# A change to a kernel

A Trainium2 kernel in raw Bass for eight cores. Each change is traced through the code before it is run; then its result is given, and at the end why.

## The inputs

From the reference program:

~~~python
D_MODEL = 1024
BATCH = 1
SEQ = 1024
DEPTH = 1
N_META = 16
HEAD_DIM = 64
CONV_WIDTH = D_MODEL // 4
CONV_HEADS = CONV_WIDTH // HEAD_DIM
CONV_K = 3
POOL_WIDTH = D_MODEL // 4
POOL_WINDOWS = (2, 4, 8, 16)
N_POOL_GROUPS = len(POOL_WINDOWS)
PG = POOL_WIDTH // N_POOL_GROUPS
ATTN_WIDTH = D_MODEL // 2
ATTN_HEADS = ATTN_WIDTH // HEAD_DIM
MIX_WIDTH = CONV_WIDTH + POOL_WIDTH + ATTN_WIDTH
IN_WIDTH = 3 * CONV_WIDTH + POOL_WIDTH + 3 * ATTN_WIDTH
D_FF = 4 * D_MODEL
Q_BLOCK = 128
EPS = 1e-6
SPLITS = (CONV_WIDTH, 2 * CONV_WIDTH, 3 * CONV_WIDTH,
          3 * CONV_WIDTH + POOL_WIDTH,
          3 * CONV_WIDTH + POOL_WIDTH + ATTN_WIDTH,
          3 * CONV_WIDTH + POOL_WIDTH + 2 * ATTN_WIDTH)
kernel_name = "hybrid_conv_pool_stickbreak_trunk"
_drawn_inputs = setup_inputs
def setup_inputs(seed: int = 0) -> dict:
    key = jax.random.key(seed)
    ks = jax.random.split(key, 12)
    f32 = jnp.float32
    nrm = lambda k, s: jax.random.normal(k, s, f32)
    return {
        "x": nrm(ks[0], (BATCH, SEQ, D_MODEL)),
        "meta_tokens": nrm(ks[1], (N_META, D_MODEL)),
        "g_mix": 1.0 + 0.02 * nrm(ks[2], (DEPTH, D_MODEL)),
        "w_in": nrm(ks[3], (DEPTH, D_MODEL, IN_WIDTH)) * D_MODEL ** -0.5,
        "w_conv": nrm(ks[4], (DEPTH, CONV_K, CONV_WIDTH)) * CONV_K ** -0.5,
        "w_pool": nrm(ks[5], (DEPTH, N_POOL_GROUPS, PG, PG)) * PG ** -0.5,
        "pool_scale": 1.0 + 0.02 * nrm(ks[6], (DEPTH, POOL_WIDTH)),
        "w_out": nrm(ks[7], (DEPTH, MIX_WIDTH, D_MODEL)) * MIX_WIDTH ** -0.5,
        "g_mlp": 1.0 + 0.02 * nrm(ks[8], (DEPTH, D_MODEL)),
        "w_up": nrm(ks[9], (DEPTH, D_MODEL, D_FF)) * D_MODEL ** -0.5,
        "w_down": nrm(ks[10], (DEPTH, D_FF, D_MODEL)) * D_FF ** -0.5,
        "g_final": 1.0 + 0.02 * nrm(ks[11], (D_MODEL,)),
    }
def setup_inputs(seed=0):
    import zlib
    import numpy as np
    out = dict(_drawn_inputs(seed))
    spreads = {}
    factors = {'meta_tokens': 2.744,
     'g_mix': 2.988,
     'pool_scale': 31.506,
     'g_mlp': 13.403,
     'g_final': 7.973}
    for name, (base, spread) in spreads.items():
        noise = np.random.default_rng([zlib.crc32(name.encode()), seed]).standard_normal(out[name].shape)
        drawn = base * np.exp(spread * noise) if base else spread * noise
        out[name] = __import__('jax').numpy.asarray(drawn.astype(out[name].dtype))
    for name, factor in factors.items():
        out[name] = (out[name] * factor).astype(out[name].dtype)
    return out
~~~

## The kernel

This version passes the check below. Parts that the changes do not touch are left out, as marked.

~~~python
from contextlib import ExitStack
import concourse.bass as bass
from concourse import mybir
F32 = mybir.dt.float32
F32R = mybir.dt.float32r
BF16 = mybir.dt.bfloat16
ALU = mybir.AluOpType
AXIS = mybir.AxisListType
ACT = mybir.ActivationFunctionType
P = 128
BANK = 512
EPS = 1e-6
CORES = 8
D, SEQ, N_META, D_FF = 1024, 1024, 16, 4096
HD, CONV, POOL, ATTN = 64, 256, 256, 512
WINDOWS = (2, 4, 8, 16)
MASKED = -float(2 ** 40)
KT = D // P
LP = N_META + SEQ
NB = SEQ // P
OWN = P // NB
HALO = 2 * OWN
PAIRS = ATTN // P
PW = 2 * P
Z_BANKS = (2, 3, 4, 7)
Z_RING = len(Z_BANKS)
Y_BANK = 5
OUT_BANKS = (6, 1)
UP_BANKS = (0, 7, 2)
TURN_BANKS = (3, 4)
H_BANKS = (3, 2, 4, 5)
SUM_BANKS = (5, 6)
V_CHUNKS = 4
Q_AT = V_CHUNKS
POOL_AT = Q_AT + PAIRS
K_AT = POOL_AT + 2
CONV_UNITS = [("cc", 0), ("cx", 0), ("cb", 0), ("cc", 1), ("cx", 1), ("cb", 1)]
CONV_AT = K_AT + PAIRS
OUT_AT = CONV_AT + len(CONV_UNITS)
DEEP_AT = OUT_AT + 3
MLP_AT = OUT_AT + KT
FG = D_FF // BANK
MLP = [("up", f, j) for j0 in (0, 2) for f in (0, 1) for j in (j0, j0 + 1)] + [("up", 2, j) for j in range(4)]
for _f in range(3, FG):
    MLP += [("down", _f - 3, j) for j in range(4)] + [("up", _f, j) for j in range(4)]
MLP += [("down", _f, j) for _f in range(FG - 3, FG) for j in range(4)]
CHUNKS = MLP_AT + len(MLP)
CW = 1024
WHOLE_KEYS = 3
K_SPLIT = N_META + P * WHOLE_KEYS
Q_WHOLE = PW - 2 * OWN * WHOLE_KEYS
HEAD_X = 272
HEAD_G = BANK + HEAD_X
HEAD_W = HEAD_G + D // P
ROW_RING = 4
ROW_OWN, ROW_META, ROWS = NB, NB + 1, NB + 2
G_MIX, G_MLP, SCALE, TAPS, NVEC = 0, 8, 16, 18, 24
def chunk_of(kind, f, j):
    return MLP_AT + MLP.index((kind, f, j))
def trunk(nc, head_in, xt, x_rows, vecs, w_pool, g_final, w_all, out):
    cursor = [-(-nc.sbuf_base // 64) * 64]
    def region(size):
        start = cursor[0]
        cursor[0] += -(-size // 32) * 32
        return start
    def at(name, shape, dt, offset):
        return nc.alloc_sbuf_tensor_at(name, shape, dt, offset=offset)
    XT = region(2 * KT * LP * 4)
    VR = region((NB + 1) * ATTN * 4)
    KR = region(2 * PAIRS * LP * 4)
    QR = region(2 * PAIRS * PW * 4)
    AR = region(2 * V_CHUNKS * CW * 4)
    RB = region(LP * 4)
    KF = region(2 * K_SPLIT * 4)
    RING = region(3 * 2 * CW * 4)
    RAW = region(4 * CW * 4)
    HI_LO = 2 * CW * 4
    RING_B = 3
    RING_C = 7
    FEAT = XT + RING_C * HI_LO
# ... lines 81 to 86 left out
    KHALF = 2 * LP * 4
    x_pack = at("x_pack", [P, 2, KT, P], F32R, KR + 2 * KHALF)
    META_LO = 32
# ... lines 90 to 95 left out
    Q_AT_END = KR + 3 * KHALF + 2 * K_SPLIT * 4 + (LP - K_SPLIT) * 4
# ... lines 97 to 119 left out
    mt_hi = at("mt_hi", [P, 2, BANK], F32R, o + 16384)
    mt_lo = at("mt_lo", [P, 2, BANK], F32R, o + 20480)
    g_final_b = at("g_final_b", [P, D], F32, o + 24576)
    o_sum = at("o_sum", [P, D], F32, o + 28672)
    h = at("h", [P, D], F32, VR)
    junk = at("junk", [P, D], F32, VR + 4096)
    o_buf = at("o_buf", [P, D], F32, VR + 8192)
    o_gain = at("o_gain", [P, D], F32, VR + 12288)
# ... lines 128 to 147 left out
    EXTRA = region(3 * CW * 4)
# ... lines 149 to 151 left out
    RING_DEEP = len(ring_deep)
    def const(name, shape, dt):
        n = 1
        for s in shape[1:]:
            n *= s
        return at(name, shape, dt, region(n * (2 if dt == BF16 else 4)))
# ... lines 158 to 168 left out
    stats = const("stats", [P, 16], F32)
    assert cursor[0] <= nc.sbuf_usable_end, (cursor[0], nc.sbuf_usable_end)
    H_SPLITS = range(MLP_AT, MLP_AT + 6)
    RAW_AT = DEEP_AT + 1
    RAW_RING = (11, 12, 13, 14, 0, 1, 2, 3)
    RAW_DEEP = (4, 5, 6, 11, 12, 13, 14, 0, 1, 2, 7, 8, 9, 10, 3)
    def raw_slot(n):
        if n < POOL_AT:
            return n % 4
        return RAW_RING[(n - POOL_AT) % len(RAW_RING)] if n < RAW_AT else RAW_DEEP[(n - RAW_AT) % len(RAW_DEEP)]
    def raw_before(n):
        return max((i for i in range(n) if raw_slot(i) == raw_slot(n)), default=None)
    def loaded(n):
        return 16 * sum(raw_slot(i) == raw_slot(n) for i in range(n + 1))
    def parts(n):
        if n < V_CHUNKS:
            return tuple(w[:, 2 * n:2 * n + 2, :].rearrange("p k n -> p (k n)") for w in (wv_hi, wv_lo))
        hi, lo = ring_b[n % RING_B] if n < DEEP_AT else ring_deep[(n - DEEP_AT) % RING_DEEP]
        return hi[:], lo[:]
    K_CUTS = [(0, K_SPLIT), (K_SPLIT, 320), (K_SPLIT + 320, 320)]
    ROW_CUTS = [(5, N_META, BANK), (6, N_META + BANK, BANK), (7, 0, N_META)]
    K_UNITS = [("k", p, c) for p in range(PAIRS) for c in range(3)]
    UNITS = [("pool", 0), ("pool", 1)] + K_UNITS[:2] + [("map", 0)] + K_UNITS[2:] + CONV_UNITS
    UNIT_ATTN = UNITS.index(("k", 2, 0))
    UNIT_CONV = UNITS.index(("cc", 0))
    X_PARTS = [(0, 0, HEAD_X), (0, HEAD_X, 256), (0, HEAD_X + 256, LP - HEAD_X - 256)] + [(1, 0, LP - BANK), (1, LP - BANK, BANK)]
    X_PARTS += [(k, 0, LP) for k in range(2, KT)]
    FIRST = sum(k == 0 for k, _, _ in X_PARTS)
    WARM_STEPS = 10
    def value_raw(k):
        return head[:, 0:ATTN] if k == 0 else raw[k // 2][:, (k % 2) * ATTN:(k % 2 + 1) * ATTN]
    def x_part(i):
        k, c0, w = X_PARTS[i]
        return head[:, ATTN:ATTN + w] if i == 0 else x_raw[:, k, c0:c0 + w]
    def x_gain(k):
        return head[:, HEAD_G + k:HEAD_G + k + 1]
    TILES = [(7, 6, 5), (4,), (3,), (2,), (1,), (0,), (-1,)]
    NT = len(TILES)
    SLOTS = 2 * NT
    WHOLE_FROM = NT
    def first(b):
        return max(b, 0)
    def width(b):
        return PW - 2 * OWN * first(b)
    def rows(b):
        return P if b >= 0 else N_META
    def keys(b):
        return slice(N_META + P * b, N_META + P * (b + 1)) if b >= 0 else slice(0, N_META)
    def offset(t, b):
        return sum(2 * width(i) for i in TILES[t % NT] if i > b)
    def cols(t):
        return sum(2 * width(i) for i in TILES[t % NT])
    def trows(t):
        return rows(TILES[t % NT][-1])
    def piece(view, t, b, a):
        o = offset(t, b) + a * width(b)
        return view[0:rows(b), o:o + width(b)]
    def both(view, t, b):
        o = offset(t, b)
        return view[0:rows(b), o:o + 2 * width(b)].rearrange("p (a n) -> p a n", a=2)
    STEPS = [(u, k) for u in range(UNIT_ATTN, len(UNITS)) for k in range(KT)]
    SHARES = {-1: 12, 0: 12, 1: 12, 2: 12, 3: 8, 4: 8, 5: 8, 6: 8, 7: 8, 8: 8}
    OUT_SLOTS = {0: 10, 1: 11, 2: 12, 3: 13}
    def steps_in(s):
        begin = sum(n for i, n in SHARES.items() if i < s)
        return STEPS[begin:begin + SHARES.get(s, 0)]
    def units_in(s):
        return [u for u, k in steps_in(s) if k == KT - 1]
    def out_in(s):
        return [k for k, i in OUT_SLOTS.items() if i == s]
    def chunk_unit(u):
        kind, i = UNITS[u][:2]
        return {"pool": POOL_AT, "k": K_AT}[kind] + i if kind in ("pool", "k") else CONV_AT + u - UNIT_CONV
    def halved(u):
        return UNITS[u][0] == "k" and UNITS[u][2] == 0
    def k_rank(u):
        return sum(halved(i) for i in range(u))
    def last_unit(n):
        return max(u for u in range(len(UNITS)) if UNITS[u][0] != "map" and chunk_unit(u) == n)
    def splits_after(u):
        return [n for n in range(POOL_AT + RING_B, DEEP_AT) if last_unit(n - RING_B) == u]
    EARLY_SPLITS = {11: (0, 1), 12: (2, 3), 13: (4,)}
    def splits_in(s):
        return ([n for u in units_in(s - 1) for n in splits_after(u)] + [DEEP_AT + i for i in EARLY_SPLITS.get(s, ())])
    SPLITS = list(range(Q_AT, POOL_AT + RING_B)) + [n for u in range(UNIT_ATTN) for n in splits_after(u)]
    SPLITS += [n for s in range(SLOTS) for n in splits_in(s)] + list(range(H_SPLITS[0], CHUNKS))
    assert sorted(SPLITS) == list(range(Q_AT, CHUNKS))
    def split_rank(n):
        return SPLITS.index(n) + 1
    def quarter(i):
        return slice((i % 2) * PW, (i % 2 + 1) * PW)
    AHEAD = 4
    LAST_TURN = chunk_of("up", FG - 1, 3) + AHEAD + 4
    UP_END = {chunk_of("up", f, 3): f for f in range(FG)}
    with ExitStack() as ctx:
        psum = ctx.enter_context(nc.psum_tensor("psum", [P, 8, BANK], F32))
        def sem(name):
            return ctx.enter_context(nc.semaphore(name))
# ... lines 267 to 273 left out
        hi_done, lo_done, out_used, mlp_used = sem("hi_done"), sem("lo_done"), sem("out_used"), sem("mlp_used")
# ... lines 275 to 279 left out
        v_ready, v_saved = sem("v_ready"), sem("v_saved")
        q_part, q_saved, q_turned, q_hi_made, q_lo_made, q_tail_made = (
            sem("q_part"), sem("q_saved"), sem("q_turned"), sem("q_hi_made"), sem("q_lo_made"), sem("q_tail_made"))
        proj_ready, proj_free, k_hi_made, k_lo_made = sem("proj_ready"), sem("proj_free"), sem("k_hi_made"), sem("k_lo_made")
        pooled_made, mixed_split = sem("pooled_made"), sem("mixed_split")
        z_ready, abs_made, exp_made, ln_made, sp_made, sp_split = (
            sem("z_ready"), sem("abs_made"), sem("exp_made"), sem("ln_made"), sem("sp_made"), sem("sp_split"))
        later_zero, later_added, sp_hi_made = sem("later_zero"), sem("later_added"), sem("sp_hi_made")
        l_hi_made, l_lo_made = sem("l_hi_made"), sem("l_lo_made")
        s_ready, a_made, a_used = sem("s_ready"), sem("a_made"), sem("a_used")
        y_hi_made, y_lo_made = sem("y_hi_made"), sem("y_lo_made")
        part_ready, h_added, h_turned, hf_made, ht_hi_made, ht_lo_made = (
            sem("part_ready"), sem("h_added"), sem("h_turned"), sem("hf_made"), sem("ht_hi_made"), sem("ht_lo_made"))
        up_ready, relu_made, m_squared, m_turned, mt_hi_made, mt_lo_made = (
            sem("up_ready"), sem("relu_made"), sem("m_squared"), sem("m_turned"), sem("mt_hi_made"), sem("mt_lo_made"))
        ss2_made, sum_ready, o_summed, ms3_made, sd3_made, r3_made, gained, stored = (
            sem("ss2_made"), sem("sum_ready"), sem("o_summed"), sem("ms3_made"), sem("sd3_made"), sem("r3_made"),
            sem("gained"), sem("stored"))
        o_made = [sem("o_made0"), sem("o_made1")]
        def used(n):
            if n < POOL_AT:
                return q_part, n - Q_AT + 1
            if n < OUT_AT:
                return proj_ready, last_unit(n) + 1
            if n < MLP_AT - 2:
                return out_used, n - OUT_AT + 1
            if n < MLP_AT:
                return part_ready, 2
            kind, f, j = MLP[n - MLP_AT]
            if kind == "up" and j == 3:
                return up_ready, f + 1
            return mlp_used, sum(MLP[i][0] == "down" or MLP[i][2] < 3 for i in range(n - MLP_AT + 1))
        block = ctx.enter_context(nc.Block())
        @block.sync
        def _(sp_eng):
            def load_chunk(n):
                before = raw_before(n)
                if before is not None and before < V_CHUNKS:
                    sp_eng.wait_ge(wv_lo_done, 2 * before + 2)
                elif before is not None:
                    sp_eng.wait_ge(lo_done, split_rank(before))
                elif raw_slot(n) == 14:
                    sp_eng.wait_ge(v_ready, NB + 1)
                elif 4 <= raw_slot(n) < 11:
                    sp_eng.wait_ge(z_ready, NT if raw_slot(n) < 7 else SLOTS)
                sp_eng.dma_start(raw[raw_slot(n)][:], w_all[n]).then_inc(raw_loaded[raw_slot(n)], 16)
            def load_x(i):
                k, c0, w = X_PARTS[i]
                sp_eng.dma_start(x_raw[:, k, c0:c0 + w], xt[:, k, c0:c0 + w]).then_inc(x_loaded[i], 16)
            def load_row(i):
                if i >= ROW_RING:
                    sp_eng.wait_ge(sq_made, i - ROW_RING + 1)
                n = N_META if i == ROW_META else P
                sp_eng.dma_start(row[i % ROW_RING][0:n, :], x_rows[i, 0:n, :]).then_inc(row_loaded[i % ROW_RING], 16)
            sp_eng.dma_start(head[:], head_in).then_inc(head_loaded, 16)
            for i in range(1, FIRST):
                load_x(i)
            sp_eng.dma_start(raw[0][:, ATTN:CW], w_all[0, :, ATTN:CW]).then_inc(raw_loaded[0], 16)
            sp_eng.wait_ge(head_loaded, 16)
            load_x(FIRST)
            load_x(FIRST + 1)
            sp_eng.wait_ge(x_loaded[FIRST - 1], 16)
            for j in range(1, V_CHUNKS):
                load_chunk(j)
                if j == 1:
                    sp_eng.wait_ge(x_loaded[FIRST + 1], 16)
                load_x(FIRST + 2 * j)
                load_x(FIRST + 2 * j + 1)
            sp_eng.dma_start(vec[:], vecs).then_inc(vec_loaded, 16)
            sp_eng.wait_ge(consts_made, 1)
            for g in range(len(WINDOWS)):
                r = (g % 2) * HD
                sp_eng.dma_start(pool_w[r:r + HD, g // 2, r:r + HD], w_pool[g]).then_inc(map_loaded, 16)
            for i in range(ROW_RING):
                load_row(i)
            for n in range(Q_AT, CHUNKS):
                load_chunk(n)
                if n == Q_AT:
                    for i in range(ROW_RING, ROWS):
                        load_row(i)
                if n == MLP_AT - 1:
                    sp_eng.wait_ge(proj_free, len(UNITS))
                    sp_eng.dma_start(x_tok[:], x_rows[ROW_OWN]).then_inc(x_tok_loaded, 16)
                if n == MLP_AT + 24:
                    sp_eng.wait_ge(y_lo_made, 4)
                    sp_eng.dma_start(g_final_b[:], g_final.partition_broadcast(P)).then_inc(g_final_loaded, 16)
            for n in range(2):
                sp_eng.wait_ge(o_made[n], 1)
                sp_eng.dma_start(out[:, n * BANK:(n + 1) * BANK], o_buf[:, n * BANK:(n + 1) * BANK]).then_inc(stored, 16)
            sp_eng.wait_ge(stored, 32)
        @block.gpsimd
        def _(pool):
            steps = [0]
            def link(ins):
                steps[0] += 1
                ins.then_inc(pool_step, 1)
                pool.wait_ge(pool_step, steps[0])
            nc.gpsimd.memset(pool_w[:], 0.0).then_inc(consts_made, 1)
            link(nc.gpsimd.memset(ones[:], 1.0))
            for eye in (ident, ident_bf):
                link(nc.gpsimd.memset(eye[:], 0.0))
                nc.gpsimd.affine_select(out=eye[:], in_=eye[:], compare_op=ALU.not_equal, fill=1.0, base=0,
                                        pattern=[[-1, P]], channel_multiplier=1).then_inc(consts_made, 1)
            link(nc.gpsimd.memset(mask_bf[:], 0.0))
            for j in range(4):
                nc.gpsimd.affine_select(out=mask_bf[:, j, :], in_=mask_bf[:, j, :], compare_op=ALU.is_gt, fill=MASKED,
                                        base=P - OWN, pattern=[[1, OWN]], channel_multiplier=-1).then_inc(consts_made, 1)
            link(nc.gpsimd.memset(neg_f[:], -1.0))
# ... lines 388 to 390 left out
            for q in (q_hi, q_lo):
                nc.gpsimd.memset(q[:].bitcast(F32), 0.0).then_inc(consts_made, 1)
            pool.wait_ge(x_lo_done, len(X_PARTS))
            nc.gpsimd.memset(q_tail[:], 0.0).then_inc(consts_made, 1)
            def split_k(u):
                _, p, c = UNITS[u]
                c0, w = K_CUTS[c]
                pool.wait_ge(k_hi_made, k_rank(u) + 1)
                nc.gpsimd.tensor_tensor(k_hl[p][:, 1, c0:c0 + w], kf[:, k_rank(u) % 2, 0:w], k_hl[p][:, 0, c0:c0 + w].bitcast(F32),
                                        ALU.subtract).then_inc(k_lo_made, 1)
# ... lines 401 to 441 left out
        def _(act):
            def split_hi(n):
                act.wait_ge(raw_loaded[raw_slot(n)], loaded(n))
                if n >= DEEP_AT + RING_C:
                    act.wait_ge(*used(n - RING_DEEP))
                elif n >= DEEP_AT:
                    act.wait_ge(proj_ready, len(UNITS))
                elif n >= Q_AT + RING_B:
                    act.wait_ge(*used(n - RING_B))
                nc.scalar.activation(parts(n)[0], raw[raw_slot(n)][:], ACT.Copy).then_inc(hi_done, 1)
            def square(i):
                n = N_META if i == ROW_META else P
                col = 0 if i == ROW_META else i + 1
                act.wait_ge(row_loaded[i % ROW_RING], 16 * (i // ROW_RING + 1))
                act.wait_ge(sq_zero, 1)
                v = row[i % ROW_RING][0:n, :]
                nc.scalar.activation(v, v, ACT.Square, accum_out=r_tok[0:n, col:col + 1]).then_inc(sq_made, 1)
            nc.scalar.preload_act_table_set("sqrt_and_others")
            for k in range(KT):
                if k == 1 or k and k % 2 == 0:
                    act.wait_ge(raw_loaded[raw_slot(k // 2)], loaded(k // 2))
                if k >= 1:
                    nc.scalar.activation(wv_hi[:, k, :], value_raw(k), ACT.Copy).then_inc(wv_hi_done, 1)
                for i, (kk, c0, w) in enumerate(X_PARTS):
                    if kk != k:
                        continue
                    act.wait_ge(head_loaded if i == 0 else x_loaded[i], 16)
                    nc.scalar.activation(xt_hl[:, 0, k, c0:c0 + w], x_part(i), ACT.Copy, scale=x_gain(k)).then_inc(x_hi_done, 1)
            for i in range(ROW_RING):
                square(i)
# ... lines 472 to 474 left out
            act.wait_ge(ms_ready, 1)
            nc.scalar.activation(r_tok[:], r_tok[:], ACT.Sqrt).then_inc(sd_ready, 1)
            split_hi(5)
            act.wait_ge(x_lo_done, len(X_PARTS))
            split_hi(6)
            act.wait_ge(r_tok_made, 1)
            act.wait_ge(sq_made, ROWS)
            def save_v(b, n):
                act.wait_ge(v_ready, n + 1)
                nc.scalar.activation(v_all[:, b + 1, :], psum[:, b, :], ACT.Copy, scale=r_tok[:, b + 1:b + 2]).then_inc(v_saved, 1)
            for b in range(NB):
                save_v(b, b)
# ... lines 487 to 494 left out
            nc.scalar.activation(q_tok[:], psum[:, 3, :], ACT.Copy,
                                 scale=r_tok[:, NB + 1:NB + 2]).then_inc(q_saved, 1)
            split_hi(POOL_AT + 2)
            def k_high(u):
                _, p, c = UNITS[u]
                c0, w = K_CUTS[c]
                act.wait_ge(proj_free, u + 1)
                nc.scalar.activation(k_hl[p][:, 0, c0:c0 + w], kf[:, k_rank(u) % 2, 0:w], ACT.Copy).then_inc(k_hi_made, 1)
            def queries_hi():
                act.wait_ge(q_turned, 1)
                act.wait_ge(consts_made, 11)
                for j in range(2):
                    r = slice(HD * j, HD * (j + 1))
                    nc.scalar.activation(q_tail[r, :, :].rearrange("p a (b t) -> p a b t", t=2 * OWN)[..., j * OWN:(j + 1) * OWN],
                                         psum[r, 4, :].rearrange("p (a b t) -> p a b t", a=PAIRS, b=NB)[:, :, WHOLE_KEYS:, :],
                                         ACT.Copy, scale=HD ** -0.5).then_inc(q_tail_made, 1)
                    nc.scalar.activation(q_hi[r, :, :].rearrange("p a (b t) -> p (a b) t", b=NB)[:, :, j * OWN:(j + 1) * OWN],
                                         psum[r, 4, :].rearrange("p (b t) -> p b t", t=OWN), ACT.Copy,
                                         scale=HD ** -0.5).then_inc(q_hi_made, 1)
            for u in range(UNIT_ATTN):
                for n in splits_after(u):
# ... lines 516 to 524 left out
            def soft(t):
# ... lines 526 to 535 left out
                act.wait_ge(abs_made, t + 1)
                nc.scalar.activation(v, v, ACT.Exp, scale=-1.0).then_inc(exp_made, 1)
                act.wait_ge(exp_made, t + 1)
                nc.scalar.activation(v, v, ACT.Ln, bias=1.0).then_inc(ln_made, 1)
            def weights(t):
                act.wait_ge(s_ready, t + 1)
                if t >= 2:
                    act.wait_ge(a_used, t - 1)
                r, w = trows(t), cols(t)
                src, dst = psum[0:r, Z_BANKS[t % Z_RING], 0:w], a_buf[0:r, t % 2, 0:w]
                nc.scalar.activation(dst, src, ACT.Exp).then_inc(a_made, 1)
            def features_hi(g):
                act.wait_ge(a_used, NT * (g + 1))
                if g == 0:
                    act.wait_ge(z_ready, NT)
                else:
                    act.wait_ge(proj_ready, len(UNITS))
                for j in range(2):
                    r = slice(HD * j, HD * (j + 1))
                    dst = feat_attn[g][r, 0].rearrange("p a (b t) -> p (a b) t", b=NB)
                    src = psum[r, Y_BANK, :].rearrange("p (b t) -> p b t", t=2 * OWN)[:, :, j * OWN:(j + 1) * OWN]
                    nc.scalar.activation(dst, src, ACT.Copy).then_inc(y_hi_made, 1)
            soft(0)
            soft(1)
# ... lines 560 to 571 left out
            def turned_hi(i):
                act.wait_ge(hf_made, i + 1)
                nc.scalar.activation(ht_hi[:, 2 * i:2 * i + 2, :].rearrange("p k t -> p (k t)"), hf[:, i // 2, quarter(i)],
                                     ACT.Copy).then_inc(ht_hi_made, 1)
            def mt_high(f):
                act.wait_ge(m_turned, f + 1)
                if f >= 2:
                    act.wait_ge(*used(chunk_of("down", f - 2, 3)))
                nc.scalar.activation(mt_hi[:, f % 2, :], psum[:, TURN_BANKS[f % 2], :], ACT.Copy).then_inc(mt_hi_made, 1)
            for n in H_SPLITS[:4]:
                split_hi(n)
# ... lines 583 to 588 left out
            for n in range(H_SPLITS[-1] + 1, CHUNKS):
                split_hi(n)
                if n == DEEP_AT + RING_C + 8:
                    act.wait_ge(h_added, 4)
                    nc.scalar.activation(junk[:], h[:], ACT.Square, accum_out=stats[:, 0:1]).then_inc(ss2_made, 1)
                f = UP_END.get(n - AHEAD)
                if f is not None:
                    act.wait_ge(up_ready, f + 1)
                    if f >= 2:
                        act.wait_ge(m_turned, f - 1)
                    nc.scalar.activation(m_buf[:, f % 2, :], psum[:, UP_BANKS[f % 3], :], ACT.Relu).then_inc(relu_made, 1)
                    act.wait_ge(relu_made, f + 1)
                    nc.scalar.activation(m_buf[:, f % 2, :], m_buf[:, f % 2, :], ACT.Square).then_inc(m_squared, 1)
                    if f >= 1:
                        mt_high(f - 1)
                if n == LAST_TURN:
                    mt_high(FG - 1)
            nc.scalar.preload_act_table_set("sqrt_and_others")
            for n in range(2):
                act.wait_ge(o_summed, n + 1)
                act.wait_ge(ss2_made, n + 1)
                nc.scalar.activation(junk[:, n * BANK:(n + 1) * BANK], o_sum[:, n * BANK:(n + 1) * BANK], ACT.Square,
                                     accum_out=stats[:, 4 + n:5 + n]).then_inc(ss2_made, 1)
            act.wait_ge(ms3_made, 1)
            act.wait_ge(ss2_made, 3)
            nc.scalar.activation(stats[:, 7:8], stats[:, 5:6], ACT.Sqrt, bias=stats[:, 6:7], scale=1.0 / D).then_inc(sd3_made, 1)
            act.wait_ge(r3_made, 1)
            act.wait_ge(gained, 2)
            nc.scalar.activation(o_buf[:, BANK:D], o_gain[:, BANK:D], ACT.Copy, scale=stats[:, 8:9]).then_inc(o_made[1], 1)
        @block.vector
        def _(dve):
            steps = [0]
            def link(ins):
                steps[0] += 1
                ins.then_inc(dve_step, 1)
                dve.wait_ge(dve_step, steps[0])
            def split_lo(n):
                hi, lo = parts(n)
                dve.wait_ge(hi_done, split_rank(n))
                nc.vector.tensor_tensor(lo, raw[raw_slot(n)][:], hi.bitcast(F32), ALU.subtract).then_inc(lo_done, 1)
            nc.vector.memset(r_tok[:], 0.0).then_inc(sq_zero, 1)
            nc.vector.memset(zeros_bf[:], 0.0).then_inc(zeros_made, 1)
            dve.wait_ge(head_loaded, 16)
            nc.vector.tensor_copy(wv_hi[:, 0, :], value_raw(0)).then_inc(wv_first_made, 1)
            for k in range(KT):
                if k == 0:
                    dve.wait_ge(wv_first_made, 1)
# ... lines 636 to 638 left out
                for i, (kk, c0, w) in enumerate(X_PARTS):
# ... lines 640 to 642 left out
                    nc.vector.scalar_tensor_tensor(xt_hl[:, 1, k, c0:c0 + w], x_part(i), x_gain(k), xt_hl[:, 0, k, c0:c0 + w].bitcast(F32),
                                                   ALU.mult, ALU.subtract).then_inc(x_lo_done, 1)
            dve.wait_ge(consts_made, 2)
            nc.vector.tensor_scalar(neg_one[:], ones[:], -1.0, None, ALU.mult).then_inc(tri_made, 1)
            nc.vector.tensor_copy(ones_r[:], ones[:])
            dve.wait_ge(x_lo_done, len(X_PARTS))
            for x in range(2):
                src = xt_hl[:, x, :, N_META:LP].rearrange("p k (b t) -> p k b t", t=P)[..., P - OWN:P]
# ... lines 651 to 657 left out
            def own(n):
                return r_row[:, N_META:LP].rearrange("p (b t) -> p b t", t=P)[:, :, P - n:P]
            def unit_psum(u, n):
                return psum[:, u % 2, 0:NB * n].rearrange("p (b t) -> p b t", b=NB)
            split_lo(Q_AT)
            dve.wait_ge(sq_made, ROWS)
            nc.vector.tensor_scalar(r_tok[:], r_tok[:], 1.0 / D, EPS, ALU.mult, ALU.add).then_inc(ms_ready, 1)
            dve.wait_ge(sd_ready, 1)
            nc.vector.reciprocal(r_tok[:], r_tok[:]).then_inc(r_tok_made, 1)
            dve.wait_ge(r_tok_made, 1)
            link(nc.vector.tensor_copy(r_tok_hi[:], r_tok[:, 0:NB + 1]))
            link(nc.vector.tensor_tensor(r_tok_lo[:], r_tok[:, 0:NB + 1], r_tok_hi[:].bitcast(F32), ALU.subtract))
            for r, d in ((r_tok_hi, diag_hi), (r_tok_lo, diag_lo)):
                nc.vector.tensor_tensor(d[:, N_META:LP].rearrange("p (b t) -> p b t", t=P),
                                        r[:, 1:NB + 1].bitcast(F32).unsqueeze(2).broadcast_to([P, NB, P]),
                                        ident[:].unsqueeze(1).broadcast_to([P, NB, P]), ALU.mult).then_inc(diag_made, 1)
                nc.vector.tensor_scalar(d[0:N_META, 0:N_META], ident[0:N_META, 0:N_META], r[0:N_META, 0:1].bitcast(F32), None,
                                        ALU.mult).then_inc(diag_made, 1)
            for n in (Q_AT + 1, Q_AT + 2):
                split_lo(n)
            dve.wait_ge(v_meta_made, 1)
            nc.vector.tensor_tensor(v_meta[0:N_META, :], v_meta[0:N_META, :], psum[0:N_META, 2, :], ALU.add).then_inc(v_meta_made, 1)
            split_lo(Q_AT + 3)
            split_lo(POOL_AT)
            for i, (bank, c0, w) in enumerate(ROW_CUTS):
                dve.wait_ge(row_ready, 1)
                nc.vector.tensor_copy(r_row[:, c0:c0 + w], psum[:, bank, 0:w]).then_inc(r_ready, 1)
            for n in range(POOL_AT + 1, POOL_AT + RING_B):
                split_lo(n)
            dve.wait_ge(r_ready, len(ROW_CUTS))
            def save_k(u):
                _, p, c = UNITS[u]
                c0, w = K_CUTS[c]
                dve.wait_ge(proj_ready, u + 1)
                if halved(u):
                    if k_rank(u) >= 2:
                        dve.wait_ge(k_lo_made, k_rank(u) - 1)
                    dst = kf[:, k_rank(u) % 2, 0:w]
                else:
                    dst = k_tail[p][:, c0 - K_SPLIT:c0 - K_SPLIT + w]
                nc.vector.tensor_tensor(dst, psum[:, u % 2, 0:w], r_row[:, c0:c0 + w], ALU.mult).then_inc(proj_free, 1)
            def queries_lo():
                for j in range(2):
                    r = slice(HD * j, HD * (j + 1))
                    hi, lo = (q[r, :, :].rearrange("p a (b t) -> p (a b) t", b=NB)[:, :, j * OWN:(j + 1) * OWN]
                              for q in (q_hi, q_lo))
                    dve.wait_ge(q_hi_made, j + 1)
                    nc.vector.scalar_tensor_tensor(lo, psum[r, 4, :].rearrange("p (b t) -> p b t", t=OWN), HD ** -0.5,
                                                   hi.bitcast(F32), ALU.mult, ALU.subtract).then_inc(q_lo_made, 1)
            def mix_pool(u, j):
                link(nc.vector.tensor_tensor(un[:], unit_psum(u, HALO), own(HALO), ALU.mult))
                nc.vector.sem_inc(proj_free, 1)
                H = HALO
# ... lines 711 to 737 left out
            def convolve(j):
                w = [vec[:, TAPS + 3 * j + i:TAPS + 3 * j + i + 1] for i in range(3)]
                link(nc.vector.tensor_scalar(conv[:], prod[:, :, 0:OWN], w[0], None, ALU.mult))
                for i in (1, 2):
                    link(nc.vector.scalar_tensor_tensor(conv[:], prod[:, :, i:i + OWN], w[i], conv[:], ALU.mult, ALU.add))
                link(nc.vector.tensor_tensor(conv[:], conv[:], own(OWN), ALU.mult))
            def save_mixer(u):
                kind, j = UNITS[u]
                dve.wait_ge(proj_ready, u + 1)
                if kind == "map":
                    for j in range(2):
                        link(nc.vector.tensor_scalar(mixed[:, 2 + j, :], psum[:, u % 2, j * P:(j + 1) * P],
                                                     vec[:, SCALE + j:SCALE + j + 1], None, ALU.mult))
                    nc.vector.sem_inc(proj_free, 1)
                elif kind == "pool":
                    mix_pool(u, j)
                else:
                    mix_conv(u, kind, j)
            def split_mixed():
                dve.wait_ge(proj_ready, len(UNITS))
                link(nc.vector.tensor_copy(feat_mixed[:, 0], mixed[:]))
                nc.vector.tensor_tensor(feat_mixed[:, 1], mixed[:], feat_mixed[:, 0].bitcast(F32),
                                        ALU.subtract).then_inc(mixed_split, 1)
# ... lines 761 to 771 left out
            def softplus(t):
# ... lines 773 to 775 left out
                nc.vector.scalar_tensor_tensor(v, psum[0:r, Z_BANKS[t % Z_RING], 0:w], 0.0, v, ALU.max,
                                               ALU.add).then_inc(sp_made, 1)
                if t >= WHOLE_FROM:
                    return
# ... lines 780 to 794 left out
            def features_lo(g):
                for j in range(2):
                    r = slice(HD * j, HD * (j + 1))
                    hi = feat_attn[g][r, 0].rearrange("p a (b t) -> p (a b) t", b=NB)
                    lo = feat_attn[g][r, 1].rearrange("p a (b t) -> p (a b) t", b=NB)
                    src = psum[r, Y_BANK, :].rearrange("p (b t) -> p b t", t=2 * OWN)[:, :, j * OWN:(j + 1) * OWN]
                    dve.wait_ge(y_hi_made, 2 * g + j + 1)
                    nc.vector.tensor_tensor(lo, src, hi.bitcast(F32), ALU.subtract).then_inc(y_lo_made, 1)
            softplus(0)
            for s in range(SLOTS):
# ... lines 805 to 821 left out
            def add_h(i):
                c = slice(i * PW, (i + 1) * PW)
                dve.wait_ge(part_ready, i // 2 + 1)
                nc.vector.tensor_tensor(h[:, c], psum[:, OUT_BANKS[i // 2], quarter(i)], x_tok[:, c], ALU.add).then_inc(h_added, 1)
            def gain_h(i):
                g = vec[:, G_MLP + 2 * i:G_MLP + 2 * i + 2].unsqueeze(2).broadcast_to([P, 2, P])
                dve.wait_ge(h_turned, i + 1)
                nc.vector.tensor_tensor(hf[:, i // 2, quarter(i)].rearrange("p (k t) -> p k t", k=2),
                                        psum[:, H_BANKS[i], 0:PW].rearrange("p (k t) -> p k t", k=2), g,
                                        ALU.mult).then_inc(hf_made, 1)
            def turned_lo(i):
                hi = ht_hi[:, 2 * i:2 * i + 2, :].rearrange("p k t -> p (k t)")
                dve.wait_ge(ht_hi_made, i + 1)
                nc.vector.tensor_tensor(ht_lo[:, 2 * i:2 * i + 2, :].rearrange("p k t -> p (k t)"), hf[:, i // 2, quarter(i)],
                                        hi.bitcast(F32), ALU.subtract).then_inc(ht_lo_made, 1)
            def mt_low(f):
                dve.wait_ge(mt_hi_made, f + 1)
                nc.vector.tensor_tensor(mt_lo[:, f % 2, :], psum[:, TURN_BANKS[f % 2], :], mt_hi[:, f % 2, :].bitcast(F32),
                                        ALU.subtract).then_inc(mt_lo_made, 1)
            dve.wait_ge(x_tok_loaded, 16)
            for n in range(2):
# ... lines 843 to 845 left out
                    add_h(i)
                for i in (2 * n, 2 * n + 1):
                    gain_h(i)
                for i in (2 * n, 2 * n + 1):
                    turned_lo(i)
            for n in H_SPLITS[4:]:
                split_lo(n)
            for n in range(H_SPLITS[-1] + 1, CHUNKS):
                split_lo(n)
                f = UP_END.get(n - AHEAD)
                if f is not None and f >= 1:
                    mt_low(f - 1)
                if n == LAST_TURN:
                    mt_low(FG - 1)
            dve.wait_ge(ss2_made, 1)
            link(nc.vector.tensor_scalar(stats[:, 1:2], stats[:, 0:1], 1.0 / D, EPS, ALU.mult, ALU.add))
            link(nc.vector.reciprocal(stats[:, 2:3], stats[:, 1:2]))
            dve.wait_ge(g_final_loaded, 16)
            for n in range(2):
                c = slice(n * BANK, (n + 1) * BANK)
                dve.wait_ge(sum_ready, n + 1)
                nc.vector.scalar_tensor_tensor(o_sum[:, c], psum[:, SUM_BANKS[n], :], stats[:, 2:3], h[:, c], ALU.mult,
                                               ALU.add).then_inc(o_summed, 1)
                dve.wait_ge(o_summed, n + 1)
                nc.vector.tensor_tensor(o_gain[:, c], o_sum[:, c], g_final_b[:, c], ALU.mult).then_inc(gained, 1)
                if n == 0:
                    dve.wait_ge(ss2_made, 2)
                    nc.vector.tensor_scalar(stats[:, 6:7], stats[:, 4:5], 1.0 / D, EPS, ALU.mult, ALU.add).then_inc(ms3_made, 1)
            dve.wait_ge(sd3_made, 1)
            nc.vector.reciprocal(stats[:, 8:9], stats[:, 7:8]).then_inc(r3_made, 1)
            dve.wait_ge(r3_made, 1)
            nc.vector.tensor_scalar(o_buf[:, 0:BANK], o_gain[:, 0:BANK], stats[:, 8:9], None, ALU.mult).then_inc(o_made[0], 1)
        @block.tensor
        def _(pe):
            def wait_chunk(n):
                pe.wait_ge(lo_done, split_rank(n))
            def value_step(b, bank, k):
                c, m = keys(b), rows(b)
                for i, (x, w) in enumerate(((0, wv_hi), (0, wv_lo), (1, wv_hi))):
                    ins = nc.tensor.matmul(psum[0:m, bank, :], xt_hl[:, x, k, c], w[:, k, :], start=(k == 0 and i == 0),
                                           stop=(k == KT - 1 and i == 2))
                if k == KT - 1:
                    ins.then_inc(v_ready, 1)
            def row_stats():
                pe.wait_ge(diag_made, 4)
                pe.wait_ge(v_saved, NB)
                for bank, c0, w in ROW_CUTS:
                    n = N_META if w == N_META else P
                    for i, d in enumerate((diag_hi, diag_lo)):
                        ins = nc.tensor.matmul(psum[:, bank, 0:w], ones_r[0:n, :], d[0:n, c0:c0 + w], start=(i == 0), stop=(i == 1))
                ins.then_inc(row_ready, 1)
# ... lines 897 to 899 left out
            def part_of(k, b):
                return next(n for n, (kk, c0, w) in enumerate(X_PARTS) if kk == k and keys(b).stop <= c0 + w)
# ... lines 902 to 920 left out
            def own_columns(x, n):
                return x[..., N_META:LP].rearrange("p s (b t) -> p s b t", t=P)[:, :, :, P - n:P]
            pe.wait_ge(v_saved, 4)
            def queries(j):
                n = Q_AT + j
                wait_chunk(n)
                hi, lo = parts(n)
                for k in (2 * j, 2 * j + 1):
                    c = slice((k % 2) * ATTN, (k % 2 + 1) * ATTN)
                    for i, (x, w) in enumerate(((0, hi), (0, lo), (1, hi))):
                        ins = nc.tensor.matmul(psum[:, 3, :], x_pack[:, x, k, :], w[:, c], start=(k == 0 and i == 0),
                                               stop=(k == KT - 1 and i == 2))
                ins.then_inc(q_part, 1)
# ... lines 934 to 937 left out
            def turn_q():
                pe.wait_ge(q_saved, 1)
                pe.wait_ge(v_saved, 5)
                for p in range(PAIRS):
                    ins = nc.tensor.transpose(psum[:, 4, p * P:(p + 1) * P], q_tok[:, p * P:(p + 1) * P], ident[:])
                ins.then_inc(q_turned, 1)
            def project(u, k):
                if UNITS[u][0] == "map":
                    if k == 0:
                        pe.wait_ge(pooled_made, 2)
                        pe.wait_ge(map_loaded, 16 * len(WINDOWS))
                        pe.wait_ge(proj_free, u - 1)
                        for j in range(2):
# ... lines 951 to 1056 left out
            def mix_out(k, n):
                wait_chunk(OUT_AT + k)
                if k == 0:
                    pe.wait_ge(proj_free, len(UNITS))
                if k < 4:
                    pe.wait_ge(mixed_split, 1)
# ... lines 1063 to 1103 left out
            def turn_h(i):
                pe.wait_ge(h_added, i + 1)
                pe.wait_ge(a_made, SLOTS)
                for k in range(2):
                    c = i * PW + k * P
                    ins = nc.tensor.transpose(psum[:, H_BANKS[i], k * P:(k + 1) * P], h[:, c:c + P], ident[:])
                ins.then_inc(h_turned, 1)
            def up(f, j):
                n = chunk_of("up", f, j)
                wait_chunk(n)
                pe.wait_ge(ht_lo_made, j + 1)
                if j == 0 and f >= 3:
                    pe.wait_ge(relu_made, f - 2)
                hi, lo = parts(n)
                for k in range(2):
                    for i, (x, w) in enumerate(((ht_hi, hi), (ht_hi, lo), (ht_lo, hi))):
                        ins = nc.tensor.matmul(psum[:, UP_BANKS[f % 3], :], x[:, 2 * j + k, :], w[:, k * BANK:(k + 1) * BANK],
                                               start=(j == 0 and k == 0 and i == 0), stop=(j == 3 and k == 1 and i == 2))
                ins.then_inc(up_ready if j == 3 else mlp_used, 1)
            def turn_m(f):
                pe.wait_ge(m_squared, f + 1)
                if f >= 2:
                    pe.wait_ge(mt_lo_made, f - 1)
                else:
                    pe.wait_ge(ht_lo_made, 2 * f + 2)
                for k in range(4):
                    ins = nc.tensor.transpose(psum[:, TURN_BANKS[f % 2], k * P:(k + 1) * P], m_buf[:, f % 2, k * P:(k + 1) * P], ident[:])
                ins.then_inc(m_turned, 1)
            def down(f, ns):
                pe.wait_ge(mt_lo_made, f + 1)
                for j in range(4):
                    n = chunk_of("down", f, j)
                    wait_chunk(n)
                    hi, lo = parts(n)
                    for d in ns:
                        c = slice(d * BANK, (d + 1) * BANK)
                        for i, (m, w) in enumerate(((mt_hi, hi), (mt_hi, lo), (mt_lo, hi))):
                            ins = nc.tensor.matmul(psum[:, SUM_BANKS[d], :], m[:, f % 2, j * P:(j + 1) * P], w[:, c],
                                                   start=(f == 0 and j == 0 and i == 0), stop=(f == FG - 1 and j == 3 and i == 2))
                        if f == FG - 1 and j == 3:
                            ins.then_inc(sum_ready, 1)
                    if f < FG - 1:
                        ins.then_inc(mlp_used, 1)
            turn_h(0)
            turn_h(1)
            for k in (6, 7):
                mix_out(k, 1)
            for f in range(2):
                for j in range(2):
                    up(f, j)
                if f == 0:
                    turn_h(2)
                    turn_h(3)
            for f in range(2):
                for j in range(2, 4):
                    up(f, j)
            turn_m(0)
            for f in range(2, FG):
                for j in range(4):
                    up(f, j)
                turn_m(f - 1)
                down(f - 2, (0, 1))
                if f == FG - 1:
                    turn_m(f)
            down(FG - 2, (0, 1))
            for d in range(2):
                down(FG - 1, (d,))
def program(nc):
    def array(name, shape, kind="ExternalInput"):
        return nc.dram_tensor(name, shape, F32, kind=kind).ap()
    trunk(nc, array("head", [P, HEAD_W]), array("xt", [P, KT, LP]), array("x_rows", [ROWS, P, D]), array("vecs", [P, NVEC]),
          array("w_pool", [len(WINDOWS), HD, HD]), array("g_final", [D]), array("w_all", [CHUNKS, P, CW]),
          array("out", [P, D], "ExternalOutput"))
    return nc
def kernel(x, meta_tokens, g_mix, w_in, w_conv, w_pool, pool_scale, w_out, g_mlp, w_up, w_down, g_final):
    import numpy as np
    import concourse.bacc as bacc
    from concourse.bass_utils import run_bass_kernel_spmd
    def tiles(w):
        return np.asarray(w).reshape(-1, P, w.shape[-1]).transpose(1, 0, 2)
    def flat(w):
        return np.ascontiguousarray(w).reshape(P, CW)
    win, wout, wup, wdown = (tiles(np.asarray(w)[0]) for w in (w_in, w_out, w_up, w_down))
    col = {"cb": 0, "cc": CONV, "cx": 2 * CONV, "pool": 3 * CONV, "q": 3 * CONV + POOL}
    col["k"], col["v"] = col["q"] + ATTN, col["q"] + 2 * ATTN
# ... lines 1189 to 1225 left out
~~~

## The check

Each version is built for the chip and then run in the instruction-level simulator with its race detector on. The run must end, and the outputs must be finite and agree with the reference within bounds. A version can fail by a data race, a semaphore race, a deadlock, NaN or inf, wrong values, a read of memory that it has not written, or a refusal by the build. The simulator fills memory that was never written with NaN and refuses most reads of bytes that still belong to an earlier tile.

## Change 1, to the kernel above

~~~diff
--- before.py
+++ after.py
@@ -30,6 +30,9 @@
 TURN_BANKS = (3, 4)
 H_BANKS = (3, 2, 4, 5)
 SUM_BANKS = (5, 6)
+LAST_CUTS = [(0, 512), (512, 256), (768, 256)]
+LAST_BANKS = (5, 6, 1)
+OUT_CUTS = [(0, 352), (352, 288), (640, 384)]
 V_CHUNKS = 4
 Q_AT = V_CHUNKS
 POOL_AT = Q_AT + PAIRS
@@ -295,7 +298,7 @@
         ss2_made, sum_ready, o_summed, ms3_made, sd3_made, r3_made, gained, stored = (
             sem("ss2_made"), sem("sum_ready"), sem("o_summed"), sem("ms3_made"), sem("sd3_made"), sem("r3_made"),
             sem("gained"), sem("stored"))
-        o_made = [sem("o_made0"), sem("o_made1")]
+        o_made = [sem("o_made0"), sem("o_made1"), sem("o_made2")]
         def used(n):
             if n < POOL_AT:
                 return q_part, n - Q_AT + 1
@@ -363,10 +366,10 @@
                 if n == MLP_AT + 24:
                     sp_eng.wait_ge(y_lo_made, 4)
                     sp_eng.dma_start(g_final_b[:], g_final.partition_broadcast(P)).then_inc(g_final_loaded, 16)
-            for n in range(2):
+            for n, (c0, w) in enumerate(OUT_CUTS[:2]):
                 sp_eng.wait_ge(o_made[n], 1)
-                sp_eng.dma_start(out[:, n * BANK:(n + 1) * BANK], o_buf[:, n * BANK:(n + 1) * BANK]).then_inc(stored, 16)
-            sp_eng.wait_ge(stored, 32)
+                sp_eng.dma_start(out[:, c0:c0 + w], o_buf[:, c0:c0 + w]).then_inc(stored, 16)
+            sp_eng.wait_ge(stored, 16 * len(OUT_CUTS))
         @block.gpsimd
         def _(pool):
             steps = [0]
@@ -604,17 +607,20 @@
                 if n == LAST_TURN:
                     mt_high(FG - 1)
             nc.scalar.preload_act_table_set("sqrt_and_others")
-            for n in range(2):
+            for n, (c0, w) in enumerate(LAST_CUTS):
                 act.wait_ge(o_summed, n + 1)
                 act.wait_ge(ss2_made, n + 1)
-                nc.scalar.activation(junk[:, n * BANK:(n + 1) * BANK], o_sum[:, n * BANK:(n + 1) * BANK], ACT.Square,
+                nc.scalar.activation(junk[:, c0:c0 + w], o_sum[:, c0:c0 + w], ACT.Square,
                                      accum_out=stats[:, 4 + n:5 + n]).then_inc(ss2_made, 1)
-            act.wait_ge(ms3_made, 1)
-            act.wait_ge(ss2_made, 3)
-            nc.scalar.activation(stats[:, 7:8], stats[:, 5:6], ACT.Sqrt, bias=stats[:, 6:7], scale=1.0 / D).then_inc(sd3_made, 1)
+            act.wait_ge(ms3_made, 2)
+            act.wait_ge(ss2_made, 1 + len(LAST_CUTS))
+            nc.scalar.activation(stats[:, 9:10], stats[:, 6:7], ACT.Sqrt, bias=stats[:, 8:9], scale=1.0 / D).then_inc(sd3_made, 1)
             act.wait_ge(r3_made, 1)
-            act.wait_ge(gained, 2)
-            nc.scalar.activation(o_buf[:, BANK:D], o_gain[:, BANK:D], ACT.Copy, scale=stats[:, 8:9]).then_inc(o_made[1], 1)
+            act.wait_ge(gained, len(LAST_CUTS))
+            c0, w = OUT_CUTS[2]
+            nc.scalar.activation(o_buf[:, c0:c0 + w], o_gain[:, c0:c0 + w], ACT.Copy, scale=stats[:, 10:11]).then_inc(o_made[2], 1)
+            act.wait_ge(o_made[2], 1)
+            nc.scalar.dma_start(out[:, c0:c0 + w], o_buf[:, c0:c0 + w]).then_inc(stored, 16)
         @block.vector
         def _(dve):
             steps = [0]
@@ -861,20 +867,30 @@
             link(nc.vector.tensor_scalar(stats[:, 1:2], stats[:, 0:1], 1.0 / D, EPS, ALU.mult, ALU.add))
             link(nc.vector.reciprocal(stats[:, 2:3], stats[:, 1:2]))
             dve.wait_ge(g_final_loaded, 16)
-            for n in range(2):
-                c = slice(n * BANK, (n + 1) * BANK)
+            for n, (c0, w) in enumerate(LAST_CUTS):
+                c = slice(c0, c0 + w)
                 dve.wait_ge(sum_ready, n + 1)
-                nc.vector.scalar_tensor_tensor(o_sum[:, c], psum[:, SUM_BANKS[n], :], stats[:, 2:3], h[:, c], ALU.mult,
-                                               ALU.add).then_inc(o_summed, 1)
+                if n < 2:
+                    d = slice(c0, c0 + BANK)
+                    nc.vector.scalar_tensor_tensor(o_sum[:, d], psum[:, LAST_BANKS[n], :], stats[:, 2:3], h[:, d], ALU.mult,
+                                                   ALU.add).then_inc(o_summed, 1)
+                else:
+                    nc.vector.scalar_tensor_tensor(o_sum[:, c], psum[:, LAST_BANKS[n], 0:w], stats[:, 2:3], o_sum[:, c], ALU.mult,
+                                                   ALU.add).then_inc(o_summed, 1)
                 dve.wait_ge(o_summed, n + 1)
                 nc.vector.tensor_tensor(o_gain[:, c], o_sum[:, c], g_final_b[:, c], ALU.mult).then_inc(gained, 1)
+                if n < 2:
+                    dve.wait_ge(ss2_made, n + 2)
                 if n == 0:
-                    dve.wait_ge(ss2_made, 2)
-                    nc.vector.tensor_scalar(stats[:, 6:7], stats[:, 4:5], 1.0 / D, EPS, ALU.mult, ALU.add).then_inc(ms3_made, 1)
+                    nc.vector.tensor_scalar(stats[:, 7:8], stats[:, 4:5], 1.0 / D, EPS, ALU.mult, ALU.add).then_inc(ms3_made, 1)
+                elif n == 1:
+                    dve.wait_ge(ms3_made, 1)
+                    nc.vector.scalar_tensor_tensor(stats[:, 8:9], stats[:, 5:6], 1.0 / D, stats[:, 7:8], ALU.mult, ALU.add).then_inc(ms3_made, 1)
             dve.wait_ge(sd3_made, 1)
-            nc.vector.reciprocal(stats[:, 8:9], stats[:, 7:8]).then_inc(r3_made, 1)
+            nc.vector.reciprocal(stats[:, 10:11], stats[:, 9:10]).then_inc(r3_made, 1)
             dve.wait_ge(r3_made, 1)
-            nc.vector.tensor_scalar(o_buf[:, 0:BANK], o_gain[:, 0:BANK], stats[:, 8:9], None, ALU.mult).then_inc(o_made[0], 1)
+            for n, (c0, w) in enumerate(OUT_CUTS[:2]):
+                nc.vector.tensor_scalar(o_buf[:, c0:c0 + w], o_gain[:, c0:c0 + w], stats[:, 10:11], None, ALU.mult).then_inc(o_made[n], 1)
         @block.tensor
         def _(pe):
             def wait_chunk(n):
@@ -1129,21 +1145,28 @@
                 for k in range(4):
                     ins = nc.tensor.transpose(psum[:, TURN_BANKS[f % 2], k * P:(k + 1) * P], m_buf[:, f % 2, k * P:(k + 1) * P], ident[:])
                 ins.then_inc(m_turned, 1)
-            def down(f, ns):
+            def finish(part):
+                c0, w = LAST_CUTS[part]
+                for j in range(4):
+                    n = chunk_of("down", FG - 1, j)
+                    wait_chunk(n)
+                    hi, lo = parts(n)
+                    for i, (m, x) in enumerate(((mt_hi, hi), (mt_hi, lo), (mt_lo, hi))):
+                        ins = nc.tensor.matmul(psum[:, LAST_BANKS[part], 0:w], m[:, (FG - 1) % 2, j * P:(j + 1) * P], x[:, c0:c0 + w],
+                                               start=(part == 2 and j == 0 and i == 0), stop=(j == 3 and i == 2), skip_group_check=True)
+                ins.then_inc(sum_ready, 1)
+            def down(f):
                 pe.wait_ge(mt_lo_made, f + 1)
                 for j in range(4):
                     n = chunk_of("down", f, j)
                     wait_chunk(n)
                     hi, lo = parts(n)
-                    for d in ns:
+                    for d in range(2):
                         c = slice(d * BANK, (d + 1) * BANK)
                         for i, (m, w) in enumerate(((mt_hi, hi), (mt_hi, lo), (mt_lo, hi))):
                             ins = nc.tensor.matmul(psum[:, SUM_BANKS[d], :], m[:, f % 2, j * P:(j + 1) * P], w[:, c],
-                                                   start=(f == 0 and j == 0 and i == 0), stop=(f == FG - 1 and j == 3 and i == 2))
-                        if f == FG - 1 and j == 3:
-                            ins.then_inc(sum_ready, 1)
-                    if f < FG - 1:
-                        ins.then_inc(mlp_used, 1)
+                                                   start=(f == 0 and j == 0 and i == 0), stop=False, skip_group_check=True)
+                    ins.then_inc(mlp_used, 1)
             turn_h(0)
             turn_h(1)
             for k in (6, 7):
@@ -1162,12 +1185,13 @@
                 for j in range(4):
                     up(f, j)
                 turn_m(f - 1)
-                down(f - 2, (0, 1))
+                down(f - 2)
                 if f == FG - 1:
                     turn_m(f)
-            down(FG - 2, (0, 1))
-            for d in range(2):
-                down(FG - 1, (d,))
+            down(FG - 2)
+            pe.wait_ge(mt_lo_made, FG)
+            for part in range(len(LAST_CUTS)):
+                finish(part)
 def program(nc):
     def array(name, shape, kind="ExternalInput"):
         return nc.dram_tensor(name, shape, F32, kind=kind).ap()
~~~

### Trace

1. The diff, hunk by hunk.
 - Constants: `LAST_CUTS` splits the last sum into columns 0:512, 512:768, 768:1024, on `LAST_BANKS` 5, 6, 1. `OUT_CUTS` splits the output into 0:352, 352:640, 640:1024.
 - `o_made` gains a third semaphore.
 - SP stores two cuts, then waits for `stored` at 48.
 - ACT: three squares into `stats` columns 4, 5, 6; Sqrt reads 6 with bias 8 and writes 9; the last scale uses column 10; ACT stores its own cut.
 - DVE: three `o_sum` steps, a two-step mean in columns 7 and 8, reciprocal 9 to 10, two output scalings.
 - PE: `finish(part)` replaces the last `down`; `down(f)` loses its `ns`, and its matmuls get `stop=False, skip_group_check=True`.
 - PE tail: waits for `mt_lo_made` at FG, then runs three `finish` calls.

2. PE arithmetic. FG is 4096/512 = 8. `down(0)` to `down(6)` accumulate all 1024 columns in banks 5 and 6, starting at `f == 0 and j == 0 and i == 0`. `finish(0)` adds f = 7 to bank 5, all 512 columns. `finish(1)` adds `x[:, 512:768]` to bank 6, columns 0:256. `finish(2)` puts `x[:, 768:1024]` into bank 1, columns 0:256, with a start at j = 0, i = 0. So bank 6, columns 256:512, holds the sum for f = 0..6 and bank 1 the f = 7 share. Each call does 4 × 3 matmuls. Inside, `w` is the width and `x` the weight, so no name is crossed.

3. Do the written bits support this? Per the Trainium skill's PSUM page, a matmul without the start flag adds where the bit is set, and a start clears its whole bank over the written quadrants. The start in `finish(2)` touches bank 1 only, so the partial sums in bank 6 survive. Parts 0 and 1 have no start and add to bits set by `down(0)`. Closed.

4. Is bank 1 free when `finish(2)` begins? The printed users are `unit_psum`, `save_k` and the map's read (all at `u % 2`), the value step with its `save_v`, and `OUT_BANKS = (6, 1)`. `add_h(2)` and `add_h(3)` read bank 1 and increment `h_added`. PE ran `turn_h(3)`, which has `pe.wait_ge(h_added, i + 1)` at 4, long before. The up banks are 0, 7, 2, the turning banks 3, 4, and the sums 5, 6. That wait closes it.

5. Could DVE and PE meet in a bank? DVE step 0 reads bank 5 after `sum_ready` 1, when PE writes bank 6. DVE step 1 reads all of bank 6 after `sum_ready` 2, when PE writes bank 1. Step 2 reads bank 1 after 3, when PE has no more work. The increment rides on the last matmul of each part, and matmuls complete in program order by the skill's TensorE page. No collision.

6. Is reading bank 6, columns 256:512, in an open group allowed? The skill's PSUM page says hardware allows a synchronised read of a partial sum in mid-group. The semaphore orders it, and every matmul carries `skip_group_check=True`. The page says that the stop flag has no observable effect on hardware. How a group that is never stopped on these columns is treated is not printed; nothing visible refuses it.

7. DVE values. n = 0: `d` = 0:512. n = 1: `d` = 512:1024, so `o_sum` there is bank 6 × r + h. n = 2: `o_sum[768:1024]` gains bank 1 × r. r is the per-row `stats[:, 2:3]`, so the sum distributes and h is added once. The n = 2 read of `o_sum[:, c]` follows `dve.wait_ge(o_summed, n + 1)` with n = 1, so its write has completed. One PSUM input and one SBUF tensor, plus a pointer scalar, all start at partition 0: legal.

8. Does ACT read `o_sum` columns that DVE is rewriting? ACT's square 1 reads 512:768; DVE step 2 rewrites 768:1024. ACT's square 2 waits for `o_summed` 3. `o_gain` step 1 also reads only 512:768. No overlap.

9. Counts on `ss2_made`: 1 from the square of `h`, then 2, 3, 4. ACT waits 1, 2, 3 before its three squares. DVE waits `n + 2`, that is 2 and 3, for n < 2. Is there a cycle? DVE at n = 1 waits for 3, which needs square 1, which needs `o_summed` 2, already issued by DVE. Square 2 needs `o_summed` 3, which DVE gives after passing 3. Final ACT wait: `1 + len(LAST_CUTS)` = 4. No cycle, and a single incrementing engine.

10. Mean: column 7 = s4/D + EPS with `ms3_made` 1; DVE waits for 1; column 8 = s5/D + column 7 with `ms3_made` 2. ACT waits for 2 and 4, then takes sqrt(s6/D + column 8). That is the complete mean plus EPS, once. `stats` has 16 columns, and columns 9 and 10 fit. DVE reads 9 after `sd3_made` and writes 10; `r3_made` is waited for on both engines. Accumulator columns 4 to 6 are written by one ACT instruction each and none is reused.

11. Output scaling on DVE now reads `o_gain[:, 0:640]`, including 512:640 from step 1. DVE has no direct wait on `gained`; is that a same-engine hazard? The skill's VectorE page warns that a following instruction may read stale data without a semaphore, and says one intervening op or a semaphore removes it. After gain 1 come the column 8 op, the step 2 add with its `dve.wait_ge(o_summed, 3)`, gain 2, the reciprocal and `dve.wait_ge(r3_made, 1)`. The queue is strict FIFO, and these waits are on later completions of that queue, so gain 0 and gain 1 are behind them. The `o_made[n]` writes cover 0:352 and 352:640 disjointly.

12. ACT's cut 640:1024 needs gains 1 and 2: `act.wait_ge(gained, len(LAST_CUTS))` is 3. It writes `o_buf`, waits for `o_made[2]`, then issues its DMA. SP waits for `o_made[0]` and `[1]`. The three stores cover 352 + 288 + 384 = 1024 columns. `stored` receives 16 from each of three DMAs, two from SP and one from ACT. Can a mix of increments meet the wait early? The only wait is at 48, the full total, so every increment is needed. An ACT-issued DMA is ordinary HWDGE.

13. Dropped pieces. The old last `down` gave no `mlp_used`; seven `down` calls still give four each, so `used` counts stand. The old wait on `mt_lo_made` for the last group is restored at FG before `finish(0)`. The `mt_hi` buffer index is 7 % 2 = 1, as before. The last four weight chunks are read three times by `finish`; no chunk after them exists to overwrite their slots.

14. Weighing. No fault was found. The riskiest new access is DVE's read of bank 6, half finished and half partial, while PE moves on; `pe` writes bank 1 then, and `dve.wait_ge(sum_ready, n + 1)` orders the read. A residual doubt is the handling of the open group, which `skip_group_check=True` addresses. The forecast is a pass.

Verdict before the run: it passes the check (chance of passing: 87 in 100).

### Result

The version passed the check. It also gave the right result on a Trainium2 chip.

## Why change 1 passed

A near version failed with a data race:

~~~text
PsumBankConflict: PSUM bank conflict (core 0): DVE READ(psum) and the earlier PE WRITE(psum) both use PSUM bank 6, partitions 0-31, and nothing orders them: the earlier instruction is PE instruction #1374 and engine DVE is only synchronized with PE instructions through #1362.
Prior Instruction I-3429 :  PE Matmult out=[dt.float32@psum_set+3328:[[4096, 128], [1, 256]]] in=[dt.float32r@rb_hi0_112_set+768:[[1024, 128], [1, 256]], dt.float32r@mt_lo_94_set+896:[[1024, 128], [1, 128]]] start_tensor_calc=False stop_tensor_calc=True tile_size=(128, 128) tile_position=(0, 0)  update:S[sum_ready]++1
[cut]
~~~

From that version to this one:

~~~diff
--- before.py
+++ after.py
@@ -32,4 +32,5 @@
 SUM_BANKS = (5, 6)
 LAST_CUTS = [(0, 512), (512, 256), (768, 256)]
+LAST_BANKS = (5, 6, 1)
 OUT_CUTS = [(0, 352), (352, 288), (640, 384)]
 V_CHUNKS = 4
@@ -870,6 +871,11 @@
                 c = slice(c0, c0 + w)
                 dve.wait_ge(sum_ready, n + 1)
-                nc.vector.scalar_tensor_tensor(o_sum[:, c], psum[:, SUM_BANKS[c0 // BANK], c0 % BANK:c0 % BANK + w], stats[:, 2:3], h[:, c],
-                                               ALU.mult, ALU.add).then_inc(o_summed, 1)
+                if n < 2:
+                    d = slice(c0, c0 + BANK)
+                    nc.vector.scalar_tensor_tensor(o_sum[:, d], psum[:, LAST_BANKS[n], :], stats[:, 2:3], h[:, d], ALU.mult,
+                                                   ALU.add).then_inc(o_summed, 1)
+                else:
+                    nc.vector.scalar_tensor_tensor(o_sum[:, c], psum[:, LAST_BANKS[n], 0:w], stats[:, 2:3], o_sum[:, c], ALU.mult,
+                                                   ALU.add).then_inc(o_summed, 1)
                 dve.wait_ge(o_summed, n + 1)
                 nc.vector.tensor_tensor(o_gain[:, c], o_sum[:, c], g_final_b[:, c], ALU.mult).then_inc(gained, 1)
@@ -1140,5 +1146,6 @@
                     ins = nc.tensor.transpose(psum[:, TURN_BANKS[f % 2], k * P:(k + 1) * P], m_buf[:, f % 2, k * P:(k + 1) * P], ident[:])
                 ins.then_inc(m_turned, 1)
-            def finish(c0, w):
+            def finish(part):
+                c0, w = LAST_CUTS[part]
                 for j in range(4):
                     n = chunk_of("down", FG - 1, j)
@@ -1146,6 +1153,6 @@
                     hi, lo = parts(n)
                     for i, (m, x) in enumerate(((mt_hi, hi), (mt_hi, lo), (mt_lo, hi))):
-                        ins = nc.tensor.matmul(psum[:, SUM_BANKS[c0 // BANK], c0 % BANK:c0 % BANK + w], m[:, (FG - 1) % 2, j * P:(j + 1) * P],
-                                               x[:, c0:c0 + w], start=False, stop=(j == 3 and i == 2), skip_group_check=True)
+                        ins = nc.tensor.matmul(psum[:, LAST_BANKS[part], 0:w], m[:, (FG - 1) % 2, j * P:(j + 1) * P], x[:, c0:c0 + w],
+                                               start=(part == 2 and j == 0 and i == 0), stop=(j == 3 and i == 2), skip_group_check=True)
                 ins.then_inc(sum_ready, 1)
             def down(f):
@@ -1184,6 +1191,6 @@
             down(FG - 2)
             pe.wait_ge(mt_lo_made, FG)
-            for c0, w in LAST_CUTS:
-                finish(c0, w)
+            for part in range(len(LAST_CUTS)):
+                finish(part)
 def program(nc):
     def array(name, shape, kind="ExternalInput"):
~~~

The place that could most easily break is bank 6, which takes sums of both the second and the third cut of `LAST_CUTS`. In the near version PE finished columns 512:768 in bank 6, incremented `sum_ready`, and went on writing columns 768:1024 in the same bank, while DVE read the first half of it after its wait. The message names that pair as a conflict: a DVE read and PE #1374, whose output is 256 columns wide and carries the `sum_ready` increment, with DVE synchronized only through #1362. The gap of 12 is one `finish` call, 4 × 3 matmuls. Disjoint columns do not help: the skill's PSUM page says that two engines in one bank and quadrant collide whatever the address, so the rule goes by bank and quadrant, not by column.

This version sends the third part to bank 1 through `LAST_BANKS = (5, 6, 1)`, and starts it there with `start=(part == 2 and j == 0 and i == 0)`. DVE, after `sum_ready` 2, reads the whole of bank 6, including the f = 0..6 sum of columns 768:1024, while PE is in bank 1; later it adds bank 1 to `o_sum`. Bank 1's earlier reader, `add_h`, is ordered before by `turn_h`'s wait on `h_added`.

The trace in hindsight. The forecast was right. Step 5 decided it: bank 5 is read while PE writes bank 6, bank 6 while PE writes bank 1, and bank 1 after PE's last matmul. Steps 2 and 7 close the split sum, and step 4 closes the reuse of bank 1. Step 4 rested on the printed users of bank 1 although parts of the PE and DVE code are left out. Step 6 left the handling of a group without a stop open; the pass settles it for these columns. The right result on the chip also agrees with the mid-group read in step 6 and the start in step 3.

To carry over. When a final accumulation is cut so that another engine can start on one part early, check that the parts still being written lie in a different PSUM bank from the part being read, because separate columns of one bank still conflict.
